# A change to a kernel

A Trainium2 kernel in Tile for eight cores. Each change is traced through the code before it is run; then its result is given, and at the end why.

## The inputs

From the reference program:

~~~python
D_MODEL = 1024
BATCH = 1
SEQ = 512
DEPTH = 2
N_A_LAYERS = DEPTH // 2
N_B_LAYERS = DEPTH - N_A_LAYERS
CONV_WIDTH = 31
HEAD_DIM = 64
N_HEADS = D_MODEL // HEAD_DIM
N_KV_HEADS = N_HEADS // 4
GROUP = N_HEADS // N_KV_HEADS
WINDOW = 128
BLOCK = 128
N_BUCKETS = 32
MAX_DISTANCE = 128
D_FF = -(-8 * D_MODEL // (3 * 256)) * 256
EPS = 1e-6
NEG_INF = -1e30
kernel_name = "yoco_conformer_swa_sink_hybrid"
_drawn_inputs = setup_float32
def setup_float32(seed: int = 0) -> dict:
    key = jax.random.key(0)
    ks = jax.random.split(key, 24)
    f32 = jnp.float32
    D, HD, KVD = D_MODEL, N_HEADS * HEAD_DIM, N_KV_HEADS * HEAD_DIM
    nrm = lambda k, shape, scale: jax.random.normal(k, shape, f32) * scale
    gain = lambda k, shape: 1.0 + 0.05 * jax.random.normal(k, shape, f32)
    return {
        "x": jax.random.normal(ks[0], (BATCH, SEQ, D), f32),
        "norm_mix": gain(ks[1], (DEPTH, D)),
        "norm_ffn": gain(ks[2], (DEPTH, D)),
        "conv_w_pw1": nrm(ks[3], (N_A_LAYERS, D, 2 * D), D ** -0.5),
        "conv_b_pw1": nrm(ks[4], (N_A_LAYERS, 2 * D), 0.02),
        "conv_w_dw": nrm(ks[5], (N_A_LAYERS, CONV_WIDTH, D), CONV_WIDTH ** -0.5),
        "conv_b_dw": nrm(ks[6], (N_A_LAYERS, D), 0.02),
        "conv_ln_g": gain(ks[7], (N_A_LAYERS, D)),
        "conv_ln_b": nrm(ks[8], (N_A_LAYERS, D), 0.02),
        "conv_w_pw2": nrm(ks[9], (N_A_LAYERS, D, D), D ** -0.5),
        "conv_b_pw2": nrm(ks[10], (N_A_LAYERS, D), 0.02),
        "norm_kv": gain(ks[11], (D,)),
        "w_kv": nrm(ks[12], (D, 2 * KVD), D ** -0.5),
        "w_q": nrm(ks[13], (N_B_LAYERS, D, HD), D ** -0.5),
        "w_o": nrm(ks[14], (N_B_LAYERS, HD, D), HD ** -0.5),
        "sinks": nrm(ks[15], (N_B_LAYERS, N_HEADS), 0.5),
        "rel_bias": nrm(ks[16], (N_BUCKETS, N_HEADS), 0.5),
        "ffn_w_up": nrm(ks[17], (DEPTH, D, 2 * D_FF), D ** -0.5),
        "ffn_w_down": nrm(ks[18], (DEPTH, D_FF, D), D_FF ** -0.5),
        "norm_final": gain(ks[19], (D,)),
    }
def setup_float32(seed=0):
    import zlib
    import numpy as np
    out = dict(_drawn_inputs(seed))
    spreads = {}
    factors = {'conv_b_pw1': 3.659, 'conv_ln_b': 4.162, 'norm_kv': 4.739, 'sinks': 8.0}
    for name, (base, spread) in spreads.items():
        noise = np.random.default_rng([zlib.crc32(name.encode()), seed]).standard_normal(out[name].shape)
        drawn = base * np.exp(spread * noise) if base else spread * noise
        out[name] = __import__('jax').numpy.asarray(drawn.astype(out[name].dtype))
    for name, factor in factors.items():
        out[name] = (out[name] * factor).astype(out[name].dtype)
    return out
def setup_inputs():
    return {k: jnp.asarray(v).astype(jnp.bfloat16) for k, v in setup_float32(0).items()}
~~~

## The kernel

This version passes the check below. Lines that stand in the diff are not repeated here, as marked.

~~~python
# ... lines 1 to 4 stand in the diff
from concourse import mybir
BF = mybir.dt.bfloat16
F32 = mybir.dt.float32
I32 = mybir.dt.int32
ACTF = mybir.ActivationFunctionType
ALU = mybir.AluOpType
AX = mybir.AxisListType
D = 1024
T = 512
NH = 2
HT = T // NH
TPH = HT // 128
CW = 31
FF = 352
EPS = 1e-6
NEG = -1e30
KT = [(0, 128), (128, 128), (256, 96)]
def input_shard_spec():
    m = ("core_a", "core_b", "hbm")
    return {
        "conv_w_dw": (None, None, m),
        "conv_b_dw": (None, m),
        "conv_ln_g": (None, m),
        "conv_ln_b": (None, m),
        "conv_w_pw2": (None, None, m),
        "conv_b_pw2": (None, m),
        "norm_ffn": (None, m),
        "norm_final": (m,),
        "w_q": (None, None, m),
        "w_o": (None, None, m),
        "sinks": (None, m),
        "rel_bias": (None, m),
        "ffn_w_down": (None, m, None),
    }
def _bias_onehot():
    e = np.zeros((33, 384), np.float32)
    for v in range(384):
        dist = 255 - v
        if 0 <= dist < 128:
            if dist < 16:
                b = dist
            else:
                lr = np.float32(np.log(np.float32(dist) / np.float32(16))) / np.float32(math.log(8.0))
                b = min(16 + int(np.float32(lr * np.float32(16))), 31)
            e[b, v] = 1.0
        else:
            e[32, v] = NEG
    return e.astype(ml_dtypes.bfloat16)
def kernel(tc, ins, outs):
    nc = tc.nc
    x = ins["x"][0]
    out = outs[0][0]
    pid = nc.partition_id()
    ident_np = np.eye(128, dtype=np.float32)
    idb_d = nc.inline_tensor(ident_np.astype(ml_dtypes.bfloat16), name="identb")
# ... lines 60 to 98 stand in the diff
        wup, wdn = [], []
        def load_ffn(l):
            u = ptile([128, 8, 2, FF], BF, f"wup{l}")
            src = ins["ffn_w_up"][l].rearrange("(k p) (s c) -> p k s c", p=128, s=2)
            for s in range(2):
                nc.sync.dma_start(out=u[:, :, s, :], in_=src[:, :, s, bass.ds(pid * FF, FF)])
            d = ptile([128, 3, D], BF, f"wdn{l}")
            nc.sync.dma_start(out=d[:, 0:2, :], in_=ins["ffn_w_down"][l, 0:256, :].rearrange("(k p) c -> p k c", p=128))
            nc.sync.dma_start(out=d[0:96, 2, :], in_=ins["ffn_w_down"][l, 256:352, :])
            wup.append(u)
            wdn.append(d)
        load_ffn(0)
        relt = ptile([33, 2], BF, "relt")
        nc.vector.memset(relt[:], 1.0)
        nc.sync.dma_start(out=relt[0:32, :], in_=ins["rel_bias"][:, :])
        oh = ptile([33, 384], BF, "oh")
        nc.sync.dma_start(out=oh[:], in_=oh_d[:, :])
        snk_b = ptile([128, 2], BF, "snkb")
        nc.sync.dma_start(out=snk_b[:], in_=ins["sinks"][0].partition_broadcast(128))
        wqkv = ptile([128, 8, 256], BF, "wqkv")
        nc.sync.dma_start(out=wqkv[:, :, 0:128], in_=ins["w_q"][0].rearrange("(k p) c -> p k c", p=128))
        wkv = ins["w_kv"][:, :].rearrange("(k p) (s g c) -> p k s g c", p=128, s=2, g=4)
        for s in range(2):
            nc.sync.dma_start(
                out=wqkv[:, :, 128 + 64 * s:192 + 64 * s].unsqueeze(2),
                in_=wkv[:, :, s, bass.ds(pid // 2, 1), :],
            )
# ... lines 126 to 203 stand in the diff
            if flip[0]:
# ... lines 205 to 226 stand in the diff
            nc.vector.scalar_tensor_tensor(out=tg[:], in0=ps[:, 128:256], scalar=rx[:], in1=bpw1[:, 1, :], op0=ALU.mult, op1=ALU.add)
            th = W.tile([128, 128], F32, name="thg")
            nc.scalar.activation(out=th[:], in_=tg[:], func=ACTF.Tanh, scale=0.5)
            ua = W.tile([128, 128], F32, name="ua")
# ... lines 231 to 327 stand in the diff
                        nc.tensor.matmul(ps[:, e * HT:(e + 1) * HT], lhsT=wdn[l][0:n, q, c * 128:(c + 1) * 128], rhs=hidT[0:n, q, :],
                                         start=(q == 0), stop=(q == 2))
# ... lines 330 to 336 stand in the diff
        for h in range(NH):
            ffn(0, h, x_h1, x_s1, x_r1)
# ... lines 339 to 450 stand in the diff
~~~

## The check

Each version is built for the chip and then run in the instruction-level simulator with its race detector on. The run must end, and the outputs must be finite and agree with the reference within bounds. A version can fail by a data race, a semaphore race, a deadlock, NaN or inf, wrong values, a read of memory that it has not written, or a refusal by the build. The simulator fills memory that was never written with NaN and refuses most reads of bytes that still belong to an earlier tile. Tile gives a tile its slot at its first write; tiles of one tag take their slots in the order in which the code first writes them, while other ready work may be reordered; a deadlock over slots is found when the kernel is built.

## Change 1, to the kernel above

~~~diff
--- before.py
+++ after.py
@@ -1,4 +1,5 @@
 import math
+from contextlib import ExitStack
 import ml_dtypes
 import numpy as np
 import concourse.bass as bass
@@ -60,39 +61,44 @@
     idf_d = nc.inline_tensor(ident_np, name="identf")
     oh_d = nc.inline_tensor(_bias_onehot(), name="onehot")
     toep_d = nc.dram_tensor("toep", [2, 128, 384], F32)
-    from contextlib import ExitStack
     with ExitStack() as es:
         P = es.enter_context(tc.sbuf_pool(name="persist", bufs=1))
         W = es.enter_context(tc.sbuf_pool(name="work", bufs=2))
-        psU = es.enter_context(tc.psum_pool(name="psU", bufs=2))
-        psM = es.enter_context(tc.psum_pool(name="psM", bufs=2))
-        psT = es.enter_context(tc.psum_pool(name="psT", bufs=2))
+        PS = es.enter_context(tc.psum_pool(name="ps", bufs=8))
         def ptile(shape, dt, name):
             return P.tile(shape, dt, name=name)
+        def bank():
+            return PS.tile([128, 512], F32, name="b")
+        def bank_bf():
+            return PS.tile([128, 512], F32, name="b")[:].bitcast(BF)
         xt = ptile([128, 4, D], BF, "xt")
         idb = ptile([128, 128], BF, "idb")
-        idf = ptile([128, 128], F32, "idf")
-        for i in range(4):
+        vmix = ptile([8, 128], BF, "vmix")
+        nc.scalar.dma_start(out=idb[:], in_=idb_d[:, :])
+        nc.scalar.dma_start(out=vmix[:], in_=ins["norm_mix"][0].rearrange("(k p) -> k p", p=128))
+        for i in range(2):
             nc.sync.dma_start(out=xt[:, i, :], in_=x[i * 128:(i + 1) * 128, :])
-        vec = ptile([64, 128], BF, "vec")
-        nc.scalar.dma_start(out=idb[:], in_=idb_d[:, :])
-        nc.vector.memset(vec[:], 0.0)
-        nc.scalar.dma_start(out=vec[38:54, :], in_=ins["norm_mix"][:, :].rearrange("l (k p) -> (l k) p", p=128))
-        nc.scalar.dma_start(out=vec[0:31, :], in_=ins["conv_w_dw"][0])
-        nc.scalar.dma_start(out=vec[31:32, :], in_=ins["conv_b_dw"][:, :])
-        nc.scalar.dma_start(out=vec[32:33, :], in_=ins["conv_ln_g"][:, :])
-        nc.scalar.dma_start(out=vec[33:34, :], in_=ins["conv_ln_b"][:, :])
-        nc.scalar.dma_start(out=vec[34:35, :], in_=ins["conv_b_pw2"][:, :])
-        nc.scalar.dma_start(out=vec[35:37, :], in_=ins["norm_ffn"][:, :])
-        nc.scalar.dma_start(out=vec[37:38, :], in_=ins["norm_final"][:].unsqueeze(0))
-        nc.scalar.dma_start(out=vec[54:62, :], in_=ins["norm_kv"][:].rearrange("(k p) -> k p", p=128))
         wpw1 = ptile([128, 8, 2, 128], BF, "wpw1")
         w1 = ins["conv_w_pw1"][0].rearrange("(k p) (s c) -> p k s c", p=128, s=2)
-        for s in range(2):
-            nc.sync.dma_start(out=wpw1[:, :, s, :], in_=w1[:, :, s, bass.ds(pid * 128, 128)])
+        nc.scalar.dma_start(out=wpw1[:, :, 0, :], in_=w1[:, :, 0, bass.ds(pid * 128, 128)])
+        nc.scalar.dma_start(out=wpw1[:, :, 1, :], in_=w1[:, :, 1, bass.ds(pid * 128, 128)])
+        for i in range(2, 4):
+            nc.sync.dma_start(out=xt[:, i, :], in_=x[i * 128:(i + 1) * 128, :])
         bpw1 = ptile([128, 2, 128], BF, "bpw1")
         b1 = ins["conv_b_pw1"][0].rearrange("(s c) -> s c", s=2)
         nc.sync.dma_start(out=bpw1[:], in_=b1[:, bass.ds(pid * 128, 128)].partition_broadcast(128))
+        vec = ptile([64, 128], BF, "vec")
+        nc.vector.memset(vec[:], 0.0)
+        nc.gpsimd.dma_start(out=vec[0:31, :], in_=ins["conv_w_dw"][0])
+        nc.gpsimd.dma_start(out=vec[31:32, :], in_=ins["conv_b_dw"][:, :])
+        nc.gpsimd.dma_start(out=vec[32:33, :], in_=ins["conv_ln_g"][:, :])
+        nc.gpsimd.dma_start(out=vec[33:34, :], in_=ins["conv_ln_b"][:, :])
+        nc.gpsimd.dma_start(out=vec[34:35, :], in_=ins["conv_b_pw2"][:, :])
+        nc.gpsimd.dma_start(out=vec[35:37, :], in_=ins["norm_ffn"][:, :])
+        nc.gpsimd.dma_start(out=vec[37:38, :], in_=ins["norm_final"][:].unsqueeze(0))
+        nc.gpsimd.dma_start(out=vec[46:54, :], in_=ins["norm_mix"][1].rearrange("(k p) -> k p", p=128))
+        nc.gpsimd.dma_start(out=vec[54:62, :], in_=ins["norm_kv"][:].rearrange("(k p) -> k p", p=128))
+        idf = ptile([128, 128], F32, "idf")
         nc.sync.dma_start(out=idf[:], in_=idf_d[:, :])
         wpw2 = ptile([128, 8, 128], BF, "wpw2")
         nc.sync.dma_start(out=wpw2[:], in_=ins["conv_w_pw2"][0].rearrange("(k p) c -> p k c", p=128))
@@ -126,78 +132,60 @@
         wo = ptile([128, 8, 128], BF, "wo")
         nc.sync.dma_start(out=wo[:], in_=ins["w_o"][0].rearrange("(k p) c -> p k c", p=128))
         load_ffn(1)
-        ones = ptile([128, 1], BF, "ones")
-        nc.vector.memset(ones[:], 1.0)
-        ones_f = ptile([128, 1], F32, "onesf")
-        nc.vector.memset(ones_f[:], 1.0)
-        vps = psT.tile([128, 512], BF, name="tp")
-        nc.tensor.transpose(vps[:, 0:64], vec[:], idb[0:64, 0:64])
-        vT = ptile([128, 64], F32, "vT")
-        nc.vector.tensor_copy(out=vT[:], in_=vps[:, 0:64])
-        wdw = vT[:, 0:31]
-        col = lambda i: vT[:, i:i + 1]
-        c_bdw, c_lng, c_lnb, c_bpw2, c_nf0, c_nf1, c_nfin = (col(i) for i in range(31, 38))
-        wpw1s = wpw1[:].rearrange("p k s c -> p k (s c)")
-        for k in range(8):
-            nc.vector.tensor_scalar(
-                out=wpw1s[:, k, :], in0=wpw1s[:, k, :],
-                scalar1=col(38 + k), scalar2=None, op0=ALU.mult)
-        diag = ptile([128, CW, 128], BF, "diag")
-        for k in range(CW):
-            nc.gpsimd.tensor_scalar(out=diag[:, k, :], in0=idb[:], scalar1=wdw[:, k:k + 1], scalar2=0.5,
-                                    op0=ALU.mult, op1=ALU.mult)
         def xbuf(name, shape, dt=BF):
             return [ptile(shape, dt, f"{name}{h}") for h in range(NH)]
-        x_ln = xbuf("xln", [8, 2 * HT], F32)
+        x_ln = xbuf("xln", [128, 8, 2 * TPH], F32)
         x_z = xbuf("xz", [128, 8, HT])
         x_h1 = xbuf("xh1", [128, 8, HT])
-        xs = xbuf("xs", [72, HT], F32)
-        x_s1, x_s2, x_s3 = ([b[32 * i:32 * i + 8, :] for b in xs] for i in range(3))
+        x_s1 = xbuf("xs1", [128, 8, TPH], F32)
         x_r1 = xbuf("xr1", [128, 8, HT])
         x_h2 = xbuf("xh2", [128, 8, HT])
+        x_s2 = xbuf("xs2", [128, 8, TPH], F32)
         x_o = xbuf("xo", [128, 8, HT])
         x_h3 = xbuf("xh3", [128, 8, HT])
-        x_r2 = xbuf("xr2", [128, 8, HT])
-        x_s4 = [b[:] for b in xbuf("xs4", [8, HT], F32)]
-        x_out = xbuf("xout", [128, TPH, 8, 128])
-        allx = [x_ln, x_z, x_h1, xs, x_r1, x_h2, x_o, x_h3, x_r2, x_s4, x_out]
+        x_s3 = xbuf("xs3", [128, 8, TPH], F32)
+        x_r2 = x_h1
+        x_s4 = xbuf("xs4", [128, 8, TPH], F32)
+        x_out = [b[:].rearrange("p r f -> p (r f)").rearrange("p (j r f) -> p j r f", j=TPH, r=8) for b in x_z]
+        allx = [x_ln, x_z, x_h1, x_s1, x_r1, x_h2, x_s2, x_o, x_h3, x_s3, x_s4]
         cc = es.enter_context(tc.collective(
             replica_groups=[list(range(8))],
-            shared_outs=[b[:] for g in allx for b in g], sems=NH * 13))
+            shared_outs=[b[:] for g in allx for b in g], sems=NH * (len(allx) + 2)))
         semi = iter(cc.sems)
         def send(dst, src, pat, kind="repeat"):
             s = next(semi)
             n = cc.remote_dma_broadcast_einops(dst, src, remote_sem=s, **{kind: pat})
             cc.wait_inc(s, n, acquire=[dst])
         AG = "R p f -> S p R f"
-        ROW = "R p f -> S (R p) f"
         A2A = "R p S f -> S p R f"
-        def rsqrt(x2, n, tag):
-            y = W.tile([128, n], F32, name="nwy_" + tag)
-            t = W.tile([128, n], F32, name="nwt_" + tag)
-            nc.vector.tensor_scalar(out=y[:].bitcast(I32), in0=x2.bitcast(I32), scalar1=-0.5,
-                                    scalar2=float(0x5F3759DF), op0=ALU.mult, op1=ALU.add)
-            for _ in range(3):
-                nc.vector.scalar_tensor_tensor(out=t[:], in0=y[:], scalar=-0.5, in1=y[:], op0=ALU.mult, op1=ALU.mult)
-                nc.vector.tensor_tensor(out=t[:], in0=t[:], in1=x2, op=ALU.mult)
-                nc.vector.scalar_tensor_tensor(out=y[:], in0=t[:], scalar=1.5, in1=y[:], op0=ALU.add, op1=ALU.mult)
-            return y
-        def send_ssq(hf, dst, tag):
+        def newton(u, n, tag, dt=F32):
+            y0 = W.tile([128, n], F32, name="nwa_" + tag)
+            nc.vector.tensor_scalar(out=y0[:].bitcast(I32), in0=u.bitcast(I32), scalar1=-0.5,
+                                    scalar2=float(0x5F3759DF - 2 ** 30), op0=ALU.mult, op1=ALU.add)
+            for step, c in enumerate((3.0, 12.0)):
+                t = W.tile([128, n], F32, name=f"nwt{step}_" + tag)
+                for j in range(n):
+                    nc.vector.scalar_tensor_tensor(out=t[:, j:j + 1], in0=y0[:, j:j + 1], scalar=u[:, j:j + 1], in1=y0[:, j:j + 1],
+                                                   op0=ALU.mult, op1=ALU.mult)
+                y1 = W.tile([128, n], F32 if step == 0 else dt, name=f"nwb{step}_" + tag)
+                nc.vector.scalar_tensor_tensor(out=y1[:], in0=t[:], scalar=c, in1=y0[:], op0=ALU.add, op1=ALU.mult)
+                y0 = y1
+            return y0
+        def send_ssq(hf, dst):
             sq = W.tile([128, HT], BF, name="sq")
             nc.scalar.activation(out=sq[:], in_=hf, func=ACTF.Square)
-            ps = psT.tile([128, 512], F32, name="tp")
-            nc.tensor.matmul(ps[0:1, 0:HT], lhsT=ones[:], rhs=sq[:], start=True, stop=True)
-            row = W.tile([1, 2 * HT], F32, name="row")
-            nc.vector.tensor_copy(out=row[:, 0:HT], in_=ps[0:1, 0:HT])
-            send(dst, row[:, 0:HT], ROW)
-        def r_from(rows, tag, base=0):
-            ps = psT.tile([128, 512], F32, name="tp")
-            for j in range(TPH):
-                nc.tensor.matmul(ps[:, j:j + 1], lhsT=rows[:, j * 128:(j + 1) * 128], rhs=ones_f[base:base + 8, :],
-                                 start=True, stop=True)
-            x2 = W.tile([128, TPH], F32, name="x2")
-            nc.vector.tensor_scalar(out=x2[:], in0=ps[:, 0:TPH], scalar1=1.0 / D, scalar2=EPS, op0=ALU.mult, op1=ALU.add)
-            return rsqrt(x2[:], TPH, "r")
+            ps = bank()
+            for j in range(TPH):
+                nc.tensor.matmul(ps[:, j:j + 1], lhsT=sq[:, j * 128:(j + 1) * 128], rhs=ones[:], start=True, stop=True)
+            cs = W.tile([128, TPH], F32, name="cs")
+            nc.vector.tensor_copy(out=cs[:], in_=ps[:, 0:TPH])
+            send(dst[:], cs[:], AG)
+        def rms(xs, a, tag):
+            s = W.tile([128, TPH], F32, name="rs_" + tag)
+            nc.vector.tensor_reduce(out=s[:], in_=xs[:].rearrange("p r j -> p j r"), axis=AX.X, op=ALU.add)
+            u = W.tile([128, TPH], F32, name="ru_" + tag)
+            nc.vector.tensor_scalar(out=u[:], in0=s[:], scalar1=-a, scalar2=-a * D * EPS, op0=ALU.mult, op1=ALU.add)
+            return newton(u[:], TPH, tag)
         flip = [0]
         def evac(out, in_):
             flip[0] ^= 1
@@ -205,22 +193,48 @@
                 nc.scalar.copy(out=out, in_=in_)
             else:
                 nc.vector.tensor_copy(out=out, in_=in_)
+        ones = ptile([128, 1], BF, "ones")
+        nc.vector.memset(ones[:], 1.0)
         xT = ptile([128, 8, T], BF, "xT")
         ssx = ptile([128, 4], F32, "ssx")
         apad = ptile([128, 30 + T], BF, "apad")
         nc.vector.memset(apad[:, 0:30], 0.0)
-        x2x = ptile([128, 4], F32, "x2x")
-        for i in range(4):
+        ux = ptile([128, 4], F32, "ux")
+        def x_tile(i):
             for g in range(2):
-                tp = psT.tile([128, 512], BF, name="tp")
+                tp = bank_bf()
                 for k in range(4):
                     nc.tensor.transpose(tp[:, k * 128:(k + 1) * 128], xt[:, i, (4 * g + k) * 128:(4 * g + k + 1) * 128], idb[:])
-                evac(xT[:, 4 * g:4 * g + 4, i * 128:(i + 1) * 128], tp[:].rearrange("p (k t) -> p k t", k=4))
+                evac(xT[:, 4 * g:4 * g + 4, i * 128:(i + 1) * 128], tp[:, 0:512].rearrange("p (k t) -> p k t", k=4))
             junk = W.tile([128, D], BF, name="junk")
             nc.scalar.activation(out=junk[:], in_=xt[:, i, :], func=ACTF.Square, accum_out=ssx[:, i:i + 1])
-            nc.vector.tensor_scalar(out=x2x[:, i:i + 1], in0=ssx[:, i:i + 1], scalar1=1.0 / D, scalar2=EPS, op0=ALU.mult, op1=ALU.add)
-            rx = rsqrt(x2x[:, i:i + 1], 1, "x")
-            ps = psM.tile([128, 512], F32, name="mm")
+        for i in range(2):
+            x_tile(i)
+        mps = bank_bf()
+        nc.tensor.transpose(mps[:, 0:8], vmix[:], idb[0:8, 0:8])
+        cmix = ptile([128, 8], F32, "cmix")
+        nc.vector.tensor_copy(out=cmix[:], in_=mps[:, 0:8])
+        wpw1s = wpw1[:].rearrange("p k s c -> p k (s c)")
+        for k in range(8):
+            nc.vector.tensor_scalar(out=wpw1s[:, k, :], in0=wpw1s[:, k, :], scalar1=cmix[:, k:k + 1], scalar2=None, op0=ALU.mult)
+        vps = bank_bf()
+        nc.tensor.transpose(vps[:, 0:64], vec[:], idb[0:64, 0:64])
+        vT = ptile([128, 64], F32, "vT")
+        nc.vector.tensor_copy(out=vT[:], in_=vps[:, 0:64])
+        col = lambda i: vT[:, i:i + 1]
+        c_bdw, c_lng, c_lnb, c_bpw2, c_nf0, c_nf1, c_nfin = (col(i) for i in range(31, 38))
+        wdw = ptile([128, CW], BF, "wdw")
+        nc.vector.tensor_scalar(out=wdw[:], in0=vps[:, 0:CW], scalar1=0.5, scalar2=None, op0=ALU.mult)
+        diag = ptile([128, CW, 128], BF, "diag")
+        for k0, k1 in ((0, 16), (16, CW)):
+            nc.vector.tensor_tensor(out=diag[:, k0:k1, :], in0=idb[:].unsqueeze(1).to_broadcast([128, k1 - k0, 128]),
+                                    in1=wdw[:, k0:k1].unsqueeze(2).to_broadcast([128, k1 - k0, 128]), op=ALU.mult)
+        for i in range(4):
+            if i >= 2:
+                x_tile(i)
+            nc.vector.tensor_scalar(out=ux[:, i:i + 1], in0=ssx[:, i:i + 1], scalar1=-0.25, scalar2=-0.25 * D * EPS, op0=ALU.mult, op1=ALU.add)
+            rx = newton(ux[:, i:i + 1], 1, "x")
+            ps = bank()
             for k in range(8):
                 nc.tensor.matmul(ps[:, 0:256], lhsT=xT[:, k, i * 128:(i + 1) * 128], rhs=wpw1s[:, k, :], start=(k == 0), stop=(k == 7))
             tg = W.tile([128, 128], F32, name="tg")
@@ -231,97 +245,101 @@
             nc.vector.scalar_tensor_tensor(out=ua[:], in0=ps[:, 0:128], scalar=rx[:], in1=bpw1[:, 0, :], op0=ALU.mult, op1=ALU.add)
             aa = W.tile([128, 128], BF, name="aa")
             nc.vector.scalar_tensor_tensor(out=aa[:], in0=th[:], scalar=1.0, in1=ua[:], op0=ALU.add, op1=ALU.mult)
-            tp = psT.tile([128, 512], BF, name="tp")
+            tp = bank_bf()
             nc.tensor.transpose(tp[:, 0:128], aa[:], idb[:])
             evac(apad[:, 30 + i * 128:30 + (i + 1) * 128], tp[:, 0:128])
-        res = ptile([128, T], BF, "res")
-        nc.vector.tensor_copy(out=res[:].unsqueeze(1), in_=xT[:, bass.ds(nc.vector.partition_id(), 1), :])
         y = [None] * NH
         for h in range(NH):
             o0 = h * HT
-            ps = psM.tile([128, 512], F32, name="mm")
+            ps = bank()
             for k in range(CW):
                 nc.tensor.matmul(ps[:, 0:HT], lhsT=diag[:, k, :], rhs=apad[:, o0 + k:o0 + k + HT], start=(k == 0), stop=(k == CW - 1))
             y[h] = ptile([128, HT], F32, f"y{h}")
             yb = W.tile([128, 2, HT], BF, name="yb")
-            nc.scalar.activation(out=yb[:, 0, :], in_=ps[:, 0:HT], func=ACTF.Identity, bias=c_bdw)
+            nc.vector.tensor_scalar(out=yb[:, 0, :], in0=ps[:, 0:HT], scalar1=c_bdw, scalar2=None, op0=ALU.add)
+            nc.scalar.activation(out=yb[:, 1, :], in_=ps[:, 0:HT], func=ACTF.Square, bias=c_bdw)
             nc.vector.tensor_scalar(out=y[h][:], in0=ps[:, 0:HT], scalar1=c_bdw, scalar2=None, op0=ALU.add)
-            nc.scalar.activation(out=yb[:, 1, :], in_=ps[:, 0:HT], func=ACTF.Square, bias=c_bdw)
-            st = psT.tile([128, 512], F32, name="tp")
-            nc.tensor.matmul(st[0:1, :], lhsT=ones[:], rhs=yb[:].rearrange("p s t -> p (s t)"), start=True, stop=True)
-            row = W.tile([1, 2 * HT], F32, name="row")
-            nc.vector.tensor_copy(out=row[:], in_=st[0:1, :])
-            send(x_ln[h][:], row[:], ROW)
-        for h in range(NH):
-            st = psT.tile([128, 512], F32, name="tp")
+            st = bank()
             for s in range(2):
                 for j in range(TPH):
-                    nc.tensor.matmul(st[:, s * TPH + j:s * TPH + j + 1],
-                                     lhsT=x_ln[h][:, s * HT + j * 128:s * HT + (j + 1) * 128],
-                                     rhs=ones_f[0:8, :], start=True, stop=True)
-            mm = W.tile([128, 2 * TPH], F32, name="lnm")
-            nc.vector.tensor_scalar(out=mm[:], in0=st[:, 0:2 * TPH], scalar1=1.0 / D, scalar2=None, op0=ALU.mult)
-            mu, ms = mm[:, 0:TPH], mm[:, TPH:2 * TPH]
-            va = W.tile([128, TPH], F32, name="lnv")
-            nc.vector.tensor_tensor(out=va[:], in0=mu, in1=mu, op=ALU.mult)
-            nc.vector.tensor_tensor(out=va[:], in0=ms, in1=va[:], op=ALU.subtract)
-            nc.vector.tensor_scalar(out=va[:], in0=va[:], scalar1=0.0, scalar2=EPS, op0=ALU.max, op1=ALU.add)
-            rs = rsqrt(va[:], TPH, "ln")
-            mr = W.tile([128, TPH], F32, name="lnmr")
-            nc.vector.tensor_tensor(out=mr[:], in0=mu, in1=rs[:], op=ALU.mult)
-            bc = psM.tile([128, 512], F32, name="mm")
+                    nc.tensor.matmul(st[:, s * TPH + j:s * TPH + j + 1], lhsT=yb[:, s, j * 128:(j + 1) * 128], rhs=ones[:],
+                                     start=True, stop=True)
+            ls = W.tile([128, 2 * TPH], F32, name="ls")
+            nc.vector.tensor_copy(out=ls[:], in_=st[:, 0:2 * TPH])
+            send(x_ln[h][:], ls[:], AG)
+        c_g2 = ptile([128, 1], F32, "cg2")
+        nc.vector.tensor_scalar(out=c_g2[:], in0=c_lng, scalar1=2.0, scalar2=None, op0=ALU.mult)
+        c_nf0h = ptile([128, 1], F32, "cnf0h")
+        nc.vector.tensor_scalar(out=c_nf0h[:], in0=c_nf0, scalar1=0.5, scalar2=None, op0=ALU.mult)
+        res = ptile([128, T], F32, "res")
+        nc.vector.tensor_scalar(out=res[:].unsqueeze(1), in0=xT[:, bass.ds(nc.vector.partition_id(), 1), :], scalar1=c_bpw2, scalar2=None, op0=ALU.add)
+        resn = ptile([128, T], F32, "resn")
+        nc.vector.tensor_scalar(out=resn[:], in0=res[:], scalar1=c_nf0, scalar2=None, op0=ALU.mult)
+        for h in range(NH):
+            s = W.tile([128, 2 * TPH], F32, name="lns")
+            nc.vector.tensor_reduce(out=s[:], in_=x_ln[h][:].rearrange("p r j -> p j r"), axis=AX.X, op=ALU.add)
+            mu = W.tile([128, TPH], F32, name="lnmu")
+            nc.vector.tensor_scalar(out=mu[:], in0=s[:, 0:TPH], scalar1=1.0 / D, scalar2=None, op0=ALU.mult)
+            mb = bank()
+            for j in range(TPH):
+                nc.tensor.matmul(mb[:, j * 128:(j + 1) * 128], lhsT=mu[:, j:j + 1].to_broadcast([128, 128]), rhs=idf[:], start=True, stop=True)
+            u = W.tile([128, TPH], F32, name="lnu")
+            nc.vector.tensor_tensor(out=u[:], in0=s[:, 0:TPH], in1=mu[:], op=ALU.mult)
+            nc.vector.tensor_tensor(out=u[:], in0=u[:], in1=s[:, TPH:2 * TPH], op=ALU.subtract)
+            u2 = W.tile([128, TPH], F32, name="lnu2")
+            nc.vector.tensor_scalar(out=u2[:], in0=u[:], scalar1=0.0, scalar2=-D * EPS, op0=ALU.min, op1=ALU.add)
+            rs = newton(u2[:], TPH, "ln")
+            t1 = W.tile([128, HT], F32, name="lnt")
+            nc.vector.tensor_tensor(out=t1[:], in0=y[h][:], in1=mb[:, 0:HT], op=ALU.subtract)
+            bc = bank()
             for j in range(TPH):
                 nc.tensor.matmul(bc[:, j * 128:(j + 1) * 128], lhsT=rs[:, j:j + 1].to_broadcast([128, 128]), rhs=idf[:], start=True, stop=True)
-                nc.tensor.matmul(bc[:, HT + j * 128:HT + (j + 1) * 128], lhsT=mr[:, j:j + 1].to_broadcast([128, 128]), rhs=idf[:], start=True, stop=True)
-            t1 = W.tile([128, HT], F32, name="lnt")
-            nc.vector.tensor_tensor(out=t1[:], in0=y[h][:], in1=bc[:, 0:HT], op=ALU.mult)
-            nc.vector.tensor_tensor(out=t1[:], in0=t1[:], in1=bc[:, HT:2 * HT], op=ALU.subtract)
             v = W.tile([128, HT], F32, name="lnz")
-            nc.vector.tensor_scalar(out=v[:], in0=t1[:], scalar1=c_lng, scalar2=c_lnb, op0=ALU.mult, op1=ALU.add)
-            th = t1
-            nc.scalar.activation(out=th[:], in_=v[:], func=ACTF.Tanh, scale=0.5)
+            nc.vector.scalar_tensor_tensor(out=v[:], in0=t1[:], scalar=c_g2[:], in1=bc[:, 0:HT], op0=ALU.mult, op1=ALU.mult)
+            vb = W.tile([128, HT], F32, name="lnvb")
+            nc.vector.tensor_scalar(out=vb[:], in0=v[:], scalar1=c_lnb, scalar2=None, op0=ALU.add)
+            th = W.tile([128, HT], F32, name="lnth")
+            nc.scalar.activation(out=th[:], in_=vb[:], func=ACTF.Tanh, scale=0.5)
             z = W.tile([128, HT], BF, name="z")
-            nc.vector.tensor_scalar(out=th[:], in0=th[:], scalar1=0.5, scalar2=0.5, op0=ALU.mult, op1=ALU.add)
-            nc.vector.tensor_tensor(out=z[:], in0=th[:], in1=v[:], op=ALU.mult)
+            nc.vector.scalar_tensor_tensor(out=z[:], in0=th[:], scalar=1.0, in1=vb[:], op0=ALU.add, op1=ALU.mult)
             send(x_z[h][:], z[:], AG)
         h1 = [None] * NH
         for h in range(NH):
-            ps = psM.tile([128, 512], F32, name="mm")
+            hc = slice(h * HT, (h + 1) * HT)
+            ps = bank()
             for k in range(8):
                 nc.tensor.matmul(ps[:, 0:HT], lhsT=wpw2[:, k, :], rhs=x_z[h][:, k, :], start=(k == 0), stop=(k == 7))
+            hs = W.tile([128, HT], BF, name="hs")
+            nc.vector.scalar_tensor_tensor(out=hs[:], in0=ps[:, 0:HT], scalar=c_nf0h[:], in1=resn[:, hc], op0=ALU.mult, op1=ALU.add)
+            send(x_h1[h][:], hs[:], AG)
             h1[h] = ptile([128, HT], F32, f"h1_{h}")
-            nc.vector.scalar_tensor_tensor(out=h1[h][:], in0=ps[:, 0:HT], scalar=c_bpw2, in1=res[:, h * HT:(h + 1) * HT], op0=ALU.add, op1=ALU.add)
-            hs = W.tile([128, HT], BF, name="hs")
-            nc.scalar.activation(out=hs[:], in_=h1[h][:], func=ACTF.Identity, scale=c_nf0)
-            send(x_h1[h][:], hs[:], AG)
-            send_ssq(h1[h][:], x_s1[h], "1")
+            nc.vector.scalar_tensor_tensor(out=h1[h][:], in0=ps[:, 0:HT], scalar=0.5, in1=res[:, hc], op0=ALU.mult, op1=ALU.add)
+            send_ssq(h1[h][:], x_s1[h])
         def ffn(l, h, xh, xs, xr):
-            r = r_from(xs[h], "f", 64 * l)
-            rh = W.tile([128, TPH], F32, name="rh")
-            nc.vector.tensor_scalar(out=rh[:], in0=r[:], scalar1=0.5, scalar2=None, op0=ALU.mult)
+            rh = rms(xs[h], 1.0, "f")
             r2 = W.tile([128, TPH], F32, name="r2")
-            nc.vector.tensor_tensor(out=r2[:], in0=rh[:], in1=r[:], op=ALU.mult)
+            nc.vector.scalar_tensor_tensor(out=r2[:], in0=rh[:], scalar=2.0, in1=rh[:], op0=ALU.mult, op1=ALU.mult)
             hidT = W.tile([128, 3, HT], BF, name="hidT")
             for j in range(TPH):
-                ps = psU.tile([128, 2, 512], F32, name="up")
-                for s in range(2):
+                pg, pu = bank(), bank()
+                for s, ps in enumerate((pg, pu)):
                     for k in range(8):
-                        nc.tensor.matmul(ps[:, s, 0:FF], lhsT=xh[h][:, k, j * 128:(j + 1) * 128], rhs=wup[l][:, k, s, :],
+                        nc.tensor.matmul(ps[:, 0:FF], lhsT=xh[h][:, k, j * 128:(j + 1) * 128], rhs=wup[l][:, k, s, :],
                                          start=(k == 0), stop=(k == 7))
                 th = W.tile([128, FF], F32, name="fth")
-                nc.scalar.activation(out=th[:], in_=ps[:, 0, 0:FF], func=ACTF.Tanh, scale=rh[:, j:j + 1])
-                a = th
-                nc.vector.scalar_tensor_tensor(out=a[:], in0=th[:], scalar=1.0, in1=ps[:, 0, 0:FF], op0=ALU.add, op1=ALU.mult)
+                nc.scalar.activation(out=th[:], in_=pg[:, 0:FF], func=ACTF.Tanh, scale=rh[:, j:j + 1])
+                a = W.tile([128, FF], F32, name="fa")
+                nc.vector.scalar_tensor_tensor(out=a[:], in0=th[:], scalar=1.0, in1=pg[:, 0:FF], op0=ALU.add, op1=ALU.mult)
                 hid = W.tile([128, FF], BF, name="hid")
-                nc.vector.scalar_tensor_tensor(out=hid[:], in0=a[:], scalar=r2[:, j:j + 1], in1=ps[:, 1, 0:FF], op0=ALU.mult, op1=ALU.mult)
-                tp = psT.tile([128, 512], BF, name="tp")
+                nc.vector.scalar_tensor_tensor(out=hid[:], in0=a[:], scalar=r2[:, j:j + 1], in1=pu[:, 0:FF], op0=ALU.mult, op1=ALU.mult)
+                tp = bank_bf()
                 for q, (o, n) in enumerate(KT):
                     nc.tensor.transpose(tp[0:n, q * 128:(q + 1) * 128], hid[:, o:o + n], idb[:])
                 nc.scalar.copy(out=hidT[:, 0:2, j * 128:(j + 1) * 128], in_=tp[:, 0:256].rearrange("p (q t) -> p q t", q=2))
                 nc.vector.tensor_copy(out=hidT[0:96, 2, j * 128:(j + 1) * 128], in_=tp[0:96, 256:384])
             part = W.tile([128, 8, HT], BF, name="part")
             for g in range(4):
-                ps = psM.tile([128, 512], F32, name="mm")
+                ps = bank()
                 for e in range(2):
                     c = 2 * g + e
                     for q, (o, n) in enumerate(KT):
@@ -330,7 +348,7 @@
                 evac(part[:, 2 * g:2 * g + 2, :], ps[:].rearrange("p (e t) -> p e t", e=2))
             send(xr[h][:], part[:], A2A, "rearrange")
         def fold(h, xr):
-            ps = psM.tile([128, 512], F32, name="mm")
+            ps = bank()
             for k in range(8):
                 nc.tensor.matmul(ps[:, 0:HT], lhsT=idb[:], rhs=xr[h][:, k, :], start=(k == 0), stop=(k == 7))
             return ps
@@ -339,112 +357,134 @@
         for k in range(8):
             nc.gpsimd.tensor_scalar(out=wqkv[:, k, 0:128], in0=wqkv[:, k, 0:128], scalar1=col(46 + k), scalar2=None, op0=ALU.mult)
             nc.gpsimd.tensor_scalar(out=wqkv[:, k, 128:256], in0=wqkv[:, k, 128:256], scalar1=col(54 + k), scalar2=None, op0=ALU.mult)
-        snk = ptile([128, 2], F32, "snk")
-        nc.vector.tensor_copy(out=snk[:], in_=snk_b[:])
+        snk = ptile([128, 2, 2], F32, "snk")
+        for j in range(2):
+            nc.vector.tensor_copy(out=snk[:, j, :], in_=snk_b[:])
+        nsnk = ptile([128, 2], F32, "nsnk")
+        nc.vector.tensor_scalar(out=nsnk[:], in0=snk_b[:], scalar1=-1.0, scalar2=None, op0=ALU.mult)
         bias8 = ptile([128, 2, 256], F32, "bias8")
         for e in range(2):
-            bp = psT.tile([128, 512], F32, name="tp")
+            bp = bank()
             nc.tensor.matmul(bp[:, 0:384], lhsT=relt[:, e:e + 1].to_broadcast([33, 128]), rhs=oh[:], start=True, stop=True)
-            bv = W.tile([128, 512], F32, name="s")[:, 0:384]
-            nc.scalar.mul(out=bv, in_=bp[:, 0:384], mul=8.0)
-            nc.sync.dma_start(out=toep_d[e, :, :], in_=bv)
+            bv = W.tile([128, 384], F32, name="bv")
+            nc.scalar.mul(out=bv[:], in_=bp[:, 0:384], mul=8.0)
+            nc.sync.dma_start(out=toep_d[e, :, :], in_=bv[:])
             nc.sync.dma_start(out=bias8[:, e, :], in_=bass.AP(toep_d, e * 128 * 384 + 127, [[383, 128], [1, 256]]))
         h2 = [None] * NH
+        h2n = [None] * NH
         for h in range(NH):
             ps = fold(h, x_r1)
+            hs = W.tile([128, HT], BF, name="hs")
+            nc.vector.tensor_tensor(out=hs[:], in0=ps[:, 0:HT], in1=h1[h][:], op=ALU.add)
+            send(x_h2[h][:], hs[:], AG)
             h2[h] = ptile([128, HT], F32, f"h2_{h}")
             nc.vector.tensor_tensor(out=h2[h][:], in0=ps[:, 0:HT], in1=h1[h][:], op=ALU.add)
-            hs = W.tile([128, HT], BF, name="hs")
-            nc.scalar.copy(out=hs[:], in_=h2[h][:])
-            send(x_h2[h][:], hs[:], AG)
-            send_ssq(h2[h][:], x_s2[h], "2")
-        qT = ptile([128, T], BF, "qT")
-        kT = ptile([128, T], BF, "kT")
+            send_ssq(h2[h][:], x_s2[h])
+            h2n[h] = ptile([128, HT], F32, f"h2n_{h}")
+            nc.scalar.activation(out=h2n[h][:], in_=h2[h][:], func=ACTF.Copy, scale=c_nf1)
+        qkT = ptile([128, 2, T], BF, "qkT")
         qkv = ptile([128, 4, 256], BF, "qkv")
-        for h in range(NH):
-            r = r_from(x_s2[h], "a", 32)
-            oT = W.tile([128, HT], BF, name="oT")
+        def attention(h):
+            r = rms(x_s2[h], 0.25, "a")
+            ps = bank()
+            tp = bank_bf()[:, 0:512].rearrange("p (s t) -> p s t", s=2)
+            for j in range(TPH):
+                n = h * TPH + j
+                for k in range(8):
+                    nc.tensor.matmul(ps[:, j * 256:(j + 1) * 256], lhsT=x_h2[h][:, k, j * 128:(j + 1) * 128], rhs=wqkv[:, k, :], start=(k == 0), stop=(k == 7))
+                nc.vector.tensor_scalar(out=qkv[:, n, :], in0=ps[:, j * 256:(j + 1) * 256], scalar1=r[:, j:j + 1], scalar2=None, op0=ALU.mult)
+                ts = slice(j * 128, (j + 1) * 128)
+                nc.tensor.transpose(tp[:, 0, ts], qkv[:, n, 0:128], idb[:])
+                for e in range(2):
+                    nc.tensor.transpose(tp[64 * e:64 * e + 64, 1, ts], qkv[:, n, 128:192], idb[:])
+            hc = slice(h * HT, (h + 1) * HT)
+            nc.vector.tensor_copy(out=qkT[:, 0, hc], in_=tp[:, 0, :])
+            nc.scalar.copy(out=qkT[:, 1, hc], in_=tp[:, 1, :])
+            nm = W.tile([128, TPH, 2], F32, name="nm")
+            dn = W.tile([128, TPH, 2], F32, name="dn")
+            es_ = W.tile([128, TPH, 2], F32, name="es")
+            sp, p = [], []
+            kws = []
             for j in range(TPH):
                 n = h * TPH + j
                 ts = slice(n * 128, (n + 1) * 128)
-                ps = psM.tile([128, 512], F32, name="mm")
-                for k in range(8):
-                    nc.tensor.matmul(ps[:, 0:256], lhsT=x_h2[h][:, k, j * 128:(j + 1) * 128], rhs=wqkv[:, k, :], start=(k == 0), stop=(k == 7))
-                nc.vector.tensor_scalar(out=qkv[:, n, :], in0=ps[:, 0:256], scalar1=r[:, j:j + 1], scalar2=None, op0=ALU.mult)
-                kk = W.tile([128, 2, 64], BF, name="kk")
-                nc.scalar.activation(out=kk[:], in_=ps[:, 128:192].unsqueeze(1).to_broadcast([128, 2, 64]), func=ACTF.Copy, scale=r[:, j:j + 1])
-                tp = psT.tile([128, 512], BF, name="tp")
-                nc.tensor.transpose(tp[:, 0:128], qkv[:, n, 0:128], idb[:])
-                nc.tensor.transpose(tp[:, 128:256], kk[:].rearrange("p a b -> p (a b)"), idb[:])
-                nc.vector.tensor_copy(out=qT[:, ts], in_=tp[:, 0:128])
-                nc.scalar.copy(out=kT[:, ts], in_=tp[:, 128:256])
                 nk = 2 if n else 1
+                kw = nk * 128
+                kws.append(nk)
                 K0 = (n + 1 - nk) * 128
+                sp = bank()
+                for e in range(2):
+                    pr = slice(64 * e, 64 * e + 64)
+                    nc.tensor.matmul(sp[:, e * 256:e * 256 + kw], lhsT=qkT[pr, 0, ts], rhs=qkT[pr, 1, K0:K0 + kw], start=True, stop=True)
+                s = W.tile([128, 2, 256], F32, name=f"s{j}")
+                pj = W.tile([128, 2, 256], BF, name=f"p{j}")
+                p.append(pj)
+                for e in range(2):
+                    nc.vector.tensor_tensor_reduce(out=s[:, e, 0:kw], in0=sp[:, e * 256:e * 256 + kw], in1=bias8[:, e, 256 - kw:256],
+                                                   scale=-0.125, scalar=nsnk[:, e:e + 1], op0=ALU.add, op1=ALU.min, accum_out=nm[:, j, e:e + 1])
+                    nc.scalar.activation(out=pj[:, e, 0:kw], in_=s[:, e, 0:kw], func=ACTF.Exp, scale=-1.0, bias=nm[:, j, e:e + 1],
+                                         accum_out=dn[:, j, e:e + 1])
+            ed = W.tile([128, TPH, 2], F32, name="ed")
+            nc.vector.tensor_tensor(out=ed[:], in0=nm[:], in1=snk[:], op=ALU.add)
+            nc.scalar.activation(out=es_[:], in_=ed[:], func=ACTF.Exp)
+            nc.vector.tensor_tensor(out=dn[:], in0=dn[:], in1=es_[:], op=ALU.add)
+            rd = W.tile([128, TPH, 2], F32, name="rd")
+            nc.vector.reciprocal(out=rd[:], in_=dn[:])
+            op = bank()
+            for j in range(TPH):
+                n = h * TPH + j
+                nk = kws[j]
                 kw = nk * 128
-                sp = psM.tile([128, 512], F32, name="mm")
-                s = W.tile([128, 512], F32, name="s")[:].rearrange("p (e k) -> p e k", e=2)
-                m = W.tile([128, 2], F32, name="m")
-                for e in range(2):
-                    pr = slice(64 * e, 64 * e + 64)
-                    nc.tensor.matmul(sp[:, e * 256:e * 256 + kw], lhsT=qT[pr, ts], rhs=kT[pr, K0:K0 + kw], start=True, stop=True)
-                    nc.vector.tensor_tensor_reduce(out=s[:, e, 0:kw], in0=sp[:, e * 256:e * 256 + kw], in1=bias8[:, e, 256 - kw:256],
-                                                   scale=0.125, scalar=snk[:, e:e + 1], op0=ALU.add, op1=ALU.max, accum_out=m[:, e:e + 1])
-                nm = W.tile([128, 2], F32, name="nm")
-                nc.vector.tensor_scalar(out=nm[:], in0=m[:], scalar1=-1.0, scalar2=None, op0=ALU.mult)
-                p = W.tile([128, 2, 256], BF, name="p")
-                dn = W.tile([128, 2], F32, name="dn")
-                es_ = W.tile([128, 2], F32, name="es")
-                for e in range(2):
-                    nc.scalar.activation(out=p[:, e, 0:kw], in_=s[:, e, 0:kw], func=ACTF.Exp, bias=nm[:, e:e + 1], accum_out=dn[:, e:e + 1])
-                    nc.scalar.activation(out=es_[:, e:e + 1], in_=nm[:, e:e + 1], func=ACTF.Exp, bias=snk[:, e:e + 1])
-                nc.vector.tensor_tensor(out=dn[:], in0=dn[:], in1=es_[:], op=ALU.add)
-                rd = W.tile([128, 2], F32, name="rd")
-                nc.vector.reciprocal(out=rd[:], in_=dn[:])
-                for e in range(2):
-                    nc.vector.tensor_scalar(out=p[:, e, 0:kw], in0=p[:, e, 0:kw], scalar1=rd[:, e:e + 1], scalar2=None, op0=ALU.mult)
-                tp = psT.tile([128, 512], BF, name="tp")
+                for e in range(2):
+                    nc.vector.tensor_scalar(out=p[j][:, e, 0:kw], in0=p[j][:, e, 0:kw], scalar1=rd[:, j, e:e + 1], scalar2=None, op0=ALU.mult)
+                tp = bank_bf()
                 for e in range(2):
                     for b in range(nk):
-                        nc.tensor.transpose(tp[:, (e * nk + b) * 128:(e * nk + b + 1) * 128], p[:, e, b * 128:(b + 1) * 128], idb[:])
+                        nc.tensor.transpose(tp[:, (e * nk + b) * 128:(e * nk + b + 1) * 128], p[j][:, e, b * 128:(b + 1) * 128], idb[:])
                 pT = W.tile([128, 512], BF, name="pT")
                 evac(pT[:, 0:2 * kw], tp[:, 0:2 * kw])
-                op = psM.tile([128, 512], F32, name="mm")
-                for e in range(2):
-                    for b in range(nk):
-                        nc.tensor.matmul(op[64 * e:64 * e + 64, 0:128], lhsT=qkv[:, n + 1 - nk + b, 192:256],
+                for b in range(nk):
+                    for e in range(2):
+                        nc.tensor.matmul(op[64 * e:64 * e + 64, j * 128:(j + 1) * 128], lhsT=qkv[:, n + 1 - nk + b, 192:256],
                                          rhs=pT[:, (e * nk + b) * 128:(e * nk + b + 1) * 128], start=(b == 0), stop=(b == nk - 1))
-                evac(oT[:, j * 128:(j + 1) * 128], op[:, 0:128])
+            oT = W.tile([128, HT], BF, name="oT")
+            evac(oT[:], op[:, 0:HT])
             send(x_o[h][:], oT[:], AG)
+        for h in range(NH):
+            attention(h)
         h3 = [None] * NH
-        for h in range(NH):
-            ps = psM.tile([128, 512], F32, name="mm")
+        h3n = [None] * NH
+        for h in range(NH):
+            ps = bank()
             for k in range(8):
                 nc.tensor.matmul(ps[:, 0:HT], lhsT=wo[:, k, :], rhs=x_o[h][:, k, :], start=(k == 0), stop=(k == 7))
+            hs = W.tile([128, HT], BF, name="hs")
+            nc.vector.scalar_tensor_tensor(out=hs[:], in0=ps[:, 0:HT], scalar=c_nf1, in1=h2n[h][:], op0=ALU.mult, op1=ALU.add)
+            send(x_h3[h][:], hs[:], AG)
             h3[h] = ptile([128, HT], F32, f"h3_{h}")
             nc.vector.tensor_tensor(out=h3[h][:], in0=ps[:, 0:HT], in1=h2[h][:], op=ALU.add)
-            hs = W.tile([128, HT], BF, name="hs")
-            nc.scalar.activation(out=hs[:], in_=h3[h][:], func=ACTF.Identity, scale=c_nf1)
-            send(x_h3[h][:], hs[:], AG)
-            send_ssq(h3[h][:], x_s3[h], "3")
+            send_ssq(h3[h][:], x_s3[h])
+            h3n[h] = ptile([128, HT], F32, f"h3n_{h}")
+            nc.scalar.activation(out=h3n[h][:], in_=h3[h][:], func=ACTF.Copy, scale=c_nfin)
         for h in range(NH):
             ffn(1, h, x_h3, x_s3, x_r2)
         for h in range(NH):
             ps = fold(h, x_r2)
+            hg = W.tile([128, HT], BF, name="hs")
+            nc.vector.scalar_tensor_tensor(out=hg[:], in0=ps[:, 0:HT], scalar=c_nfin, in1=h3n[h][:], op0=ALU.mult, op1=ALU.add)
             h4 = W.tile([128, HT], F32, name="lnt")
             nc.vector.tensor_tensor(out=h4[:], in0=ps[:, 0:HT], in1=h3[h][:], op=ALU.add)
-            send_ssq(h4[:], x_s4[h], "4")
-            hg = W.tile([128, HT], BF, name="hs")
-            nc.scalar.activation(out=hg[:], in_=h4[:], func=ACTF.Identity, scale=c_nfin)
-            tp = psT.tile([128, 512], BF, name="tp")
+            send_ssq(h4[:], x_s4[h])
+            tp = bank_bf()
             for j in range(TPH):
                 nc.tensor.transpose(tp[:, j * 128:(j + 1) * 128], hg[:, j * 128:(j + 1) * 128], idb[:])
             og = W.tile([128, TPH, 128], BF, name="og")
             nc.vector.tensor_copy(out=og[:], in_=tp[:, 0:HT].rearrange("p (j c) -> p j c", j=TPH))
-            send(x_out[h][:], og[:], "R p j f -> S p j R f")
-        for h in range(NH):
-            r = r_from(x_s4[h], "o")
+            send(x_out[h], og[:], "R p j f -> S p j R f")
+        for h in range(NH):
+            r = rms(x_s4[h], 0.25, "o")
             for j in range(TPH):
                 n = h * TPH + j
                 fo = xt[:, n, :]
-                nc.vector.tensor_scalar(out=fo, in0=x_out[h][:, j, :, :].rearrange("p r f -> p (r f)"), scalar1=r[:, j:j + 1], scalar2=None, op0=ALU.mult)
+                nc.vector.tensor_scalar(out=fo.rearrange("p (r f) -> p r f", r=8), in0=x_out[h][:, j, :, :], scalar1=r[:, j:j + 1], scalar2=None, op0=ALU.mult)
                 nc.sync.dma_start(out=out[n * 128:(n + 1) * 128, :], in_=fo)
~~~

### Trace

1. Hunks in order.
 - Hunk 1 moves the `ExitStack` import.
 - Hunk 2 replaces psU/psM/psT with `PS` (bufs=8, tag "b"). It moves loads to scalar and gpsimd queues, adds `vmix`, and moves `norm_mix[1]` to vec rows 46:54.
 - Hunk 3 reshapes `x_ln` and the `x_s*` buffers to partition-major, aliases `x_r2 = x_h1` and `x_out` onto `x_z`, and replaces `rsqrt` with `newton` and `r_from` with `rms`.
 - Hunk 4 reorders x tiles, `cmix`, `vT`, `wdw` and `diag`.
 - Hunk 5 covers conv statistics, layer norm, h1 and ffn (tags lnmu, lnvb, lnth, fa).
 - Hunk 6 changes the bank in `fold`.
 - Hunk 7 covers snk/nsnk, bias, h2, a rewritten `attention`, h3, and the output.

2. PSUM space. `PS` has 8 slots of [128, 512] F32 = 2 KiB, one bank each, so 8 of 8 banks. The old pools took 2×2 + 2 + 2 = 8. `bank_bf` views a slot as [128, 1024] BF, and every user slices at most 512 columns. Space closes.

3. Slots. The widest holding is in `attention`: `ps`, `tp`, then one `sp` per j, later `op` and a `tp` per j. No tile waits for a read that comes after eight further first writes. In W (bufs=2), `s0`, `s1`, `p0`, `p1` are one tile per call each, and `nwt0`, `nwb0`, `nwt1`, `nwb1` are separate tags per step. No slot cycle appears.

4. SBUF. Removing x_r2 and x_out saves 16384 B per partition, the old x_ln and xs nearly 6 KiB, and `row` 4 KiB. Added are about 1 KiB (res), 2 KiB (resn), 4 KiB (h2n, h3n), 4 KiB (lnvb, lnth), about 3 KiB each for fa and bv, and about 6 KiB for s and p. Growth is small or negative.

5. Does `newton` give the right scale with a negative `u`? The int32 of a negative float is bits − 2^31. Times −0.5 that is −bits/2 + 2^30, and adding `0x5F3759DF - 2 ** 30` restores the usual seed. Step one, `(t + 3.0) * y0`, is 2× a Newton step. Step two has t = −4|u|y², so `12.0` factors out 4, giving 16/sqrt(|u|) overall. With |u| = a·D(ms+eps) and sqrt(1024) = 32, the result is 0.5·r/sqrt(a). For a = 1 it is r/2 (`rh`); for a = 0.25 it is r. `r2 = 2·rh·rh` = r²/2, as before.

6. Layer norm: u = s0·mu − s1 = −D·var, then `min 0` and `- D*EPS`, so rs is half the true one and `c_g2` = 2g repairs it. z = (th+1)·vb is twice silu, undone by `scalar=0.5` in h1 and by `c_nf0h` in hs. `res` now carries c_bpw2 and `resn` is res·c_nf0. Values agree.

7. Does anything read a moved vector before it exists? `cmix` comes from `vmix` with `idb[0:8, 0:8]`, both loaded by DMA. Columns 38 to 45 of vT are now zero, but no printed read of `col(38 + k)` remains; `col(46 + k)` and `col(54 + k)` are filled. `ones` is written before the first `send_ssq` call. `idf` is loaded before `mb`. These close.

8. Aliases: can a peer's x_r2[h] land while this core still reads x_h1[h]? A peer sends x_r2[h] after it has every x_h3[h]. This core sends x_h3[h] after x_o[h] and x_h2[h] from all, which needs x_r1[h] from all, which this core sends after `ffn(0, h)` has read x_h1[h]. The chain holds for each h. For x_out on x_z, the wpw2 matmuls read x_z[h] before `send(x_h1[h][:], ...)`, far upstream. Both are ordered.

9. Semaphores: `len(allx)` is 11, plus 2, times 2 = 26. Sends per half are ln, z, h1, s1, r1, h2, s2, o, h3, s3, r2, s4, out = 13. 26 of 26, one each.

10. `attention`, first part. `ps` holds j=0 in columns 0:256 and j=1 in 256:512. Group j=0 is finished before j=1 starts with `start=(k == 0)`, so clearing the bank's bits loses no data. Key transposes go to `tp[64 * e:64 * e + 64, 1, ts]` from all 128 input rows: the same row span and different column tiles, which may share a bank.

11. Scores. The new lines are
 `for e in range(2): pr = slice(64 * e, 64 * e + 64)`
 `nc.tensor.matmul(sp[:, e * 256:e * 256 + kw], lhsT=qkT[pr, 0, ts], rhs=qkT[pr, 1, K0:K0 + kw], start=True, stop=True)`
 and only after that loop do the `tensor_tensor_reduce` calls read `sp`. For n=0, kw=128: e=0 uses SBUF partitions 0:64 and writes columns 0:128; e=1 uses 64:128 and writes 256:384. For n=1 to 3, kw=256: columns 0:256 and 256:512. Each output covers all 128 partitions of one 2 KiB bank.

12. What orders the e=0 matmul against the e=1 matmul? Operand rows starting at 0 and at 64 make two row tiles of K=64. The Trainium skill (PSUM page) says different row tiles may not access one bank at the same time, that software must synchronise them, and that such writes raise a collision error at 4 or more columns. The TensorE page has matmuls on different row groups running concurrently, starting about 4 ns apart, so queue order does not separate them. Tile gives two TensorE instructions of one bank queue order only, which does not suffice across row tiles.

13. Did the removed code have a separator? There the reduction for e=0 stood between the matmuls: matmul e=0, vector read of `sp`, matmul e=1. Tile serialises PE and VectorE on one bank, so e=1 waited for the read, and the read for e=0. The split loop removes that vector read. Nothing new stands between the pair: both operands are ready at once from `qkT`, and `sp` is a single tile. The suspicion is not closed; the pair meets in the first attention tile and in all four.

14. Remaining places. `op` writes 64-row outputs with `lhsT=qkv[:, ...]` on all 128 rows, so these are column tiles in different quadrants; interleaving e within b keeps each quadrant's bits intact. Softmax signs: s is negated, nm is the min with −snk, and `scale=-1.0, bias=nm` gives exp(score − max); `ed = nm + snk` matches the sink. Each vector operation has at most one PSUM tensor input. Whether `pid` may index a scalar-queue DMA depends on the builder; no printed line forbids it.

15. Weighing. Arithmetic, slots, semaphores and aliases hold. The one fault found is the pair of score matmuls from row tiles 0 and 64 into one `sp` bank with nothing but queue order between them. The forecast is a PSUM bank conflict in the first `attention` call; the doubt is whether the check reports collisions between row tiles.

Verdict before the run: it fails with a data race (chance of passing: 17 in 100).

### Result

The version failed with a data race.

~~~text
concourse.bass_interp.WorkerRaceCondition: Worker process crashed during simulation: 1 (exit code 1), 2 (exit code 1), 3 (exit code 1), 4 (exit code 1), 5 (exit code 1), 6 (exit code 1), 7 (exit code 1), 8 (exit code 1)
Worker 1 raised bass_rust.PsumBankConflict: PSUM bank conflict (core 0): PE WRITE(b_988) and the earlier PE WRITE(b_988) both use PSUM bank 5, partitions 0-31, and nothing orders them: the earlier instruction is PE instruction #666 and engine PE is only synchronized with PE instructions through #664. PSUM collision: two Tensor Engine matmuls from different row tiles (stationary operands at SBUF partitions 0 and 64, tiling mode 64x128) write the same PSUM bank quadrant (partitions 0-127 and 0-127) without ordering. The PE array runs different row tiles of one tiling mode concurrently; on trn2 t [cut]
Prior Instruction I-989 :  PE Matmult wait:S[Activation_88]>=39 out=[dt.float32@b_988_set:[[512, 128], [1, 128]]] in=[dt.bfloat16@qkT_939_set+512:[[1024, 64], [1, 128]], dt.bfloat16@qkT_939_set:[[1024, 64], [1, 128]]] start_tensor_calc=True stop_tensor_calc=True tile_size=(64, 128) tile_position=(0, 0) ldweights=False  layer=timed_kernel
Current Instruction I-990 :  PE Matmult out=[dt.float32@b_988_set+256:[[512, 128], [1, 128]]] in=[dt.bfloat16@qkT_939_set+66048:[[1024, 64], [1, 128]], dt.bfloat16@qkT_939_set+65536:[[1024, 64], [1, 128]]] start_tensor_calc=True stop_tensor_calc=True tile_size=(64, 128) tile_position=(64, 0) ldweights=False  update:S[PE_88]+=2 layer=timed_kernel
Prior Instruction Traceback:
File "kernel.py", line 454, in kernel
attention(h)
File "kernel.py", line 418, in attention
nc.tensor.matmul(sp[:, e * 256:e * 256 + kw], lhsT=qkT[pr, 0, ts], rhs=qkT[pr, 1, K0:K0 + kw], start=True, stop=True)
~~~

## Trying a fix

Steps 11 to 13 found it: instructions I-989 and I-990 are the `e=0` and `e=1` score matmuls, with operands at partitions 0 and 64, writing one `sp` tile, `b_988`, in bank 5. PE #666 is unsynchronised beyond #664. The message is cut. Giving each `e` its own bank removes the shared target.

~~~diff
--- before.py
+++ after.py
@@ -413,13 +413,13 @@
                 kws.append(nk)
                 K0 = (n + 1 - nk) * 128
-                sp = bank()
+                sp = [bank(), bank()]
                 for e in range(2):
                     pr = slice(64 * e, 64 * e + 64)
-                    nc.tensor.matmul(sp[:, e * 256:e * 256 + kw], lhsT=qkT[pr, 0, ts], rhs=qkT[pr, 1, K0:K0 + kw], start=True, stop=True)
+                    nc.tensor.matmul(sp[e][:, 0:kw], lhsT=qkT[pr, 0, ts], rhs=qkT[pr, 1, K0:K0 + kw], start=True, stop=True)
                 s = W.tile([128, 2, 256], F32, name=f"s{j}")
                 pj = W.tile([128, 2, 256], BF, name=f"p{j}")
                 p.append(pj)
                 for e in range(2):
-                    nc.vector.tensor_tensor_reduce(out=s[:, e, 0:kw], in0=sp[:, e * 256:e * 256 + kw], in1=bias8[:, e, 256 - kw:256],
+                    nc.vector.tensor_tensor_reduce(out=s[:, e, 0:kw], in0=sp[e][:, 0:kw], in1=bias8[:, e, 256 - kw:256],
                                                    scale=-0.125, scalar=nsnk[:, e:e + 1], op0=ALU.add, op1=ALU.min, accum_out=nm[:, j, e:e + 1])
                     nc.scalar.activation(out=pj[:, e, 0:kw], in_=s[:, e, 0:kw], func=ACTF.Exp, scale=-1.0, bias=nm[:, j, e:e + 1],
~~~

The two live score tiles occupy different banks, so row tiles 0 and 64 no longer share one. A reused slot waits for its vector read. PSUM still totals eight banks; each call now first-writes four score tiles, all released by reductions that need no later bank, so no slot cycle appears. The other printed matmuls that share a bank start their operands at partition 0. The remaining risk is a fault after the first attention tile that this stop hid. Chance of passing: 82 in 100.

The patched version passed the check.

The pass confirms that the pair was the fault that stopped the run, and no second fault shows; the patched version was not run on a chip. The patch cures it: row tiles 0 and 64 write different banks, and no wait is put between them. Each `attention` call now takes two more tiles from the eight `PS` slots. No other printed matmul pair shows the slip.

## Why change 1 failed

The PSUM page of the Trainium skill decides: different row tiles may not write one bank at the same time, and software must order them. Before the change, the `tensor_tensor_reduce` for e=0 stood between the two matmuls, and serialising PE and VectorE on that bank held e=1 back. A chip would be harmed: the skill measured error 1004 at four or more columns, and each score matmul writes at least 128.

The trace in hindsight. The forecast was right. Step 13 decided it, by finding that the removed vector read of `sp` had separated the pair, after step 12 supplied the row-tile rule.

One false wording: step 1 says the diff "moves `norm_mix[1]` to vec rows 46:54". Layer 1 already sat there, since the old load filled `vec[38:54, :]` with 8 rows per layer. Only layer 0 left, for `vmix`.

The result settles step 15's doubt: the check does report row-tile collisions. Step 14's doubt over `pid` on a scalar-queue DMA also closes, since the kernel built and simulated. Step 13's "all four" rests on the code: the failing run stopped at the first pair, and the patched version no longer has the shared bank.

To carry over. When score matmuls with K=64 operands at partitions 0 and 64 are batched ahead of their reads, check whether a read by another engine was the only thing ordering two row tiles in one PSUM bank. If so, give each row tile its own bank.
